# A change to a kernel

A Trainium2 kernel in raw Bass. Each change is traced through the code before it is run; then its result is given, and at the end why.

## The inputs

From the reference program:

~~~python
D_MODEL = 1024
BATCH = 1
SEQ = 1024
DEPTH = 1
N_MIXERS = 3
PLE_DIM = 256
EPS = 1e-6
ATTN_HEADS = 16
ATTN_KV_HEADS = 4
ATTN_HEAD_DIM = 64
WINDOW = 128
ATTN_BLOCK = 128
CONV_WIDTH = 31
SSM_EXPAND = 2
SSM_D_INNER = SSM_EXPAND * D_MODEL
SSM_HEAD_DIM = 64
SSM_HEADS = SSM_D_INNER // SSM_HEAD_DIM
SSM_GROUPS = 8
SSM_STATE = 128
SSM_CONV = 4
SSM_CHUNK = 128
MLP_HIDDEN = 4 * D_MODEL
kernel_name = "hybrid_swa_conformer_ssd_trunk"
~~~

The reference program's inputs, by name, type and shape:

~~~text
x: float32 [1, 1024, 1024]
p: float32 [1, 1, 1024, 256]
mix_norm_g: float32 [1, 1024]
mlp_norm_g: float32 [1, 1024]
ple_norm_g: float32 [1, 1024]
a_wqkv: float32 [1, 1024, 1536]
a_q_norm_g: float32 [1, 64]
a_k_norm_g: float32 [1, 64]
a_sinks: float32 [1, 16]
a_wo: float32 [1, 1024, 1024]
b_w_pw1: float32 [0, 1024, 2048]
b_b_pw1: float32 [0, 2048]
b_w_dw: float32 [0, 31, 1024]
b_b_dw: float32 [0, 1024]
b_ln_g: float32 [0, 1024]
b_ln_b: float32 [0, 1024]
b_w_pw2: float32 [0, 1024, 1024]
b_b_pw2: float32 [0, 1024]
c_w_in: float32 [0, 1024, 6176]
c_w_conv: float32 [0, 4, 4096]
c_b_conv: float32 [0, 4096]
c_dt_bias: float32 [0, 32]
c_A_log: float32 [0, 32]
c_D: float32 [0, 32]
c_norm_g: float32 [0, 2048]
c_w_out: float32 [0, 2048, 1024]
m_w1: float32 [1, 1024, 4096]
m_w2: float32 [1, 4096, 1024]
ple_w_proj: float32 [1, 256, 1024]
ple_w_gate: float32 [1, 1024, 1024]
~~~

## The kernel

This version passes the check below. Parts that the changes do not touch are left out, as marked.

~~~python
from contextlib import ExitStack
import concourse.bass as bass
from concourse import mybir
F32 = mybir.dt.float32
F32R = mybir.dt.float32r
ALU = mybir.AluOpType
ACT = mybir.ActivationFunctionType
AX = mybir.AxisListType
P = 128
BANK = 512
EPS = 1e-6
WO_DVE, WO_POOL = (0, 1, 4, 5, 6, 7), (2, 3)
# ... lines 13 to 30 left out
def trunk_layer(nc, x, p, mix_g, mlp_g, ple_g, wqkv, gq, gk, sinks, wo, w1, w2, w_proj, w_gate, out):
    T, D = x.shape
    HD = gq.shape[0]
    H = sinks.shape[0]
    QKV = wqkv.shape[1]
    KV = (QKV // HD - H) // 2
    G = H // KV
    NB = T // P
    KT = D // P
# ... lines 40 to 44 left out
    assert (KT, NB, G, KV, HD, NG, PT, NC) == (8, 8, 4, 4, 64, 8, 2, 2)
# ... lines 46 to 56 left out
    with ExitStack() as ctx:
        def sem(name):
            return ctx.enter_context(nc.semaphore(name))
# ... lines 60 to 69 left out
        wo_raw = sb("wo_raw", [P, KT, D], F32)
# ... lines 71 to 75 left out
        gain = sb("gain", [P, D], F32)
        ident = sb("ident", [P, P], F32)
        gq_s = sb("gq_s", [P, 1], F32)
# ... lines 79 to 93 left out
        columns = sb("columns", [P, KT + 2], F32)
        mix_col, gq_col, gk_col = columns[:, 0:KT], columns[:, KT:KT + 1], columns[:, KT + 1:KT + 2]
# ... lines 96 to 98 left out
        xT = sb("xT", [P, 2, KT, P], F32R, in_a)
        kn = sb("kn", [P, 2 * KV * HD], F32, in_a)
        qn = sb("qn", [P, H * HD], F32, in_a)
        qT = sb("qT", [P, H, P], F32R, in_a)
        kT = sb("kT", [P, 2, KV, 2, P], F32R, in_a)
        vnext = sb("vnext", [P, KV * HD], F32, in_a)
        vz = sb("vz", [P, 2, 2, (2 * KV + 1) * HD], F32R, in_a)
# ... lines 106 to 114 left out
        uT_f = sb("uT_f", [P, 2, KT, T], F32, first_uT)
        first_uT.close()
        uT = sb("uT", [P, 2, KT, T], F32R, in_b)
# ... lines 118 to 127 left out
        heads = {"k": kn[:], "q0": qn[:, 0:H // 2 * HD], "q8": qn[:, H // 2 * HD:H * HD]}
        wq_q = WA[:].rearrange("p (s k n) -> p s k n", s=2, k=KT)
        wq_kv = WB[:].rearrange("p (s k n) -> p s k n", s=2, k=KT)
        wo_s = WA[:].rearrange("p (s k n) -> p s k n", s=2, k=KT)
        w1_s = WB[:].rearrange("p (s k n) -> p s k n", s=2, k=KT)
        w2_s = WA[:, 0:8192].rearrange("p (s k n) -> p s k n", s=2, k=MT)
        hid = WA[:, 8192:16384].rearrange("p (s k n) -> p s k n", s=2, k=MT)
        g1_s = WA[:, 0:8192].rearrange("p (s k n) -> p s k n", s=2, k=KT)
        wp_s = WA[:, 8192:12288].rearrange("p (s k n) -> p s k n", s=2, k=PT)
        eT = WA[:, 12288:16384].rearrange("p (s k n) -> p s k n", s=2, k=PT)
        pair = [ctx.enter_context(nc.psum_tensor(f"pair{i}", [P, 2, BANK], F32)) for i in range(4)]
        ps = [pair[i // 2][:, i % 2, :] for i in range(8)]
# ... lines 140 to 147 left out
        z_buf = {"z11": xr[:], "z21": RES[:, 4, :], "z12": RES[:, 5, :], "z22": RES[:, 6, :],
                 "m1": RES[:, 7, :], "m2": hn[:], "m5": gain[:]}
# ... lines 150 to 198 left out
            return uT[:, s, 4 * k0 + 2 * which:4 * k0 + 2 * which + 2, n0 * BANK:(n0 + 1) * BANK]
        def unit(t, what):
            return raw2[unit_of[t, what] % R2].rearrange("p (k n) -> p k n", k=2)
        posts = [(j, m, i) for j in range(len(PRODUCTS)) for m in range(4) for i in range(len(PRODUCTS[j][4]))]
        def post_tile(n):
            j, m, i = posts[n]
            r, c, op = PRODUCTS[j][4][i]
            return 4 * r + m, c, op
        def posts_until(j):
            return sum(1 for x in posts if x[0] <= j)
        pv_bank = ps[7]
        proj_bank = {"k": ps[0], "q0": ps[1], "q8": ps[0]}
        score_bank = (ps[2], ps[3])
        pT_bank = (ps[4], ps[5])
        tr_bank = (ps[6], ps[1])
        consts_in = sem("consts_in")
        gain_in = sem("gain_in")
        x_in = sem("x_in")
        row_moved = [sem(f"row_moved{i}") for i in range(8)]
        ring_in = [sem(f"ring_in{i}") for i in range(2)]
        emb_in = sem("emb_in")
        out_done = sem("out_done")
        ident_ready = sem("ident_ready")
        ident_zero = sem("ident_zero")
        half_ready = sem("half_ready")
        zeros_ready = sem("zeros_ready")
        dist_step = sem("dist_step")
        bias_first = sem("bias_first")
        bias_full = sem("bias_full")
        scales_ready = sem("scales_ready")
        w_hi = sem("w_hi")
        w_split = sem("w_split")
        wb_in = [sem(f"wb_in{k}") for k in range(KT)]
        wo_hi = sem("wo_hi")
        wo_lo = sem("wo_lo")
        wo_lo_pool = sem("wo_lo_pool")
        x_squared = sem("x_squared")
        x_var = sem("x_var")
# ... lines 237 to 242 stand in the diff
        xT_hi = sem("xT_hi")
        xT_ready = sem("xT_ready")
        projected = {X: sem(f"{X}_projected") for X in PARTS}
        squared = {X: sem(f"{X}_squared") for X in PARTS}
        summed = {X: sem(f"{X}_summed") for X in PARTS}
        var_ready = {X: sem(f"{X}_var_ready") for X in PARTS}
        rstd_ready = {X: sem(f"{X}_rstd_ready") for X in PARTS}
        normed = {X: sem(f"{X}_normed") for X in PARTS}
        turned = {X: sem(f"{X}_turned") for X in PARTS}
        T_hi = {X: sem(f"{X}_T_hi") for X in PARTS}
        T_ready = {X: sem(f"{X}_T_ready") for X in PARTS}
        k_shifted = sem("k_shifted")
        v_staged = sem("v_staged")
        v_shifted = sem("v_shifted")
        v_hi = sem("v_hi")
        v_ready = sem("v_ready")
        scores_ready = sem("scores_ready")
        biased = sem("biased")
        nmax_ready = sem("nmax_ready")
        sink_placed = sem("sink_placed")
        exps_done = sem("exps_done")
        rden_ready = sem("rden_ready")
        probs_ready = sem("probs_ready")
        probs_turned = sem("probs_turned")
        pT_hi = sem("pT_hi")
        pT_ready = sem("pT_ready")
        pv_done = sem("pv_done")
        attended = sem("attended")
        oT_hi = sem("oT_hi")
        oT_ready = sem("oT_ready")
        wo_half = sem("wo_half")
        xr_in = sem("xr_in")
        h_added = sem("h_added")
        h_squared = sem("h_squared")
        h_var = sem("h_var")
        h_rstd = sem("h_rstd")
        hn_ready = sem("hn_ready")
        uT_done = sem("uT_done")
# ... lines 281 to 338 left out
                    "proj": lambda: wp_s[:, s, k, :]}[kind]()
        def wqkv_in(u):
            return (ring_in[u - 8] if u in (8, 9) else row_moved[u % 10], 16)
        def raw_wqkv(u):
            return (ring[:, u - 8, :] if u in (8, 9) else RES[:, u % 10, :]).rearrange("p (k n) -> p k n", k=2)
        def shaped(raw, like):
            return raw if len(like.shape) == 2 else raw.rearrange("p (k n) -> p k n", k=like.shape[1])
        def pos(r):
            return (r % 2) * 2 + r // 2
        turn_bank = {"q0": ps[1], "q8": ps[6]}
        def q_rows(odd, s):
            return slice(HD, P) if odd != (s == LO) else slice(0, HD)
        def q_heads(X, odd):
            at = 0 if X == "q0" else H // 2
            return slice(at + odd, at + H // 2, 2)
        def out_bank(b, odd, c):
            return ps[6] if isinstance(b, int) and (b, c) == (1, 0) else ps[2 * odd + c]
        def half_done(b, hf):
            if isinstance(b, int) and b < 2:
                return {(0, 0): 1, (1, 0): 2, (0, 1): 3, (1, 1): 4}[b, hf]
            return 2 * b + hf + 1
        def b_banks(odd):
            return (ps[6], ps[7]) if odd else (ps[4], ps[5])
        def d_banks(odd):
            return (ps[2], ps[3]) if odd else (ps[0], ps[1])
        @block.sync
        def _(sp):
            def load_x(b):
                sp.wait_ge(xT_done, 2 * b)
                sp.wait_ge(x_squared, b)
                sp.dma_start(xb[:], x[bass.ds(b * P, P), :]).then_inc(x_in, 16)
            sp.dma_start(xb[:], x[0:P, :]).then_inc(x_in, 16)
            for u in range(U_W1):
                if u >= 10:
                    sp.wait_ge(w_split, u - 10 + 1)
                col = (2 * BANK, 0, BANK)[u // 4]
                sp.dma_start(raw_wqkv(u),
                             rows_of(wqkv, u % 4, col, BANK)).then_inc(*wqkv_in(u))
# ... lines 377 to 383 stand in the diff
                sp.dma_start(wo_raw[:, k, :], wo[k * P:(k + 1) * P, :]).then_inc(wb_in[k], 16)
            def load_residual(b):
                sp.wait_ge(h_added, 2 * b)
                sp.dma_start(xr[:], x[bass.ds(b * P, P), :]).then_inc(xr_in, 16)
            for k in range(4):
                if k >= 2:
                    sp.wait_ge(w_split, U_W1 + k - 1)
                else:
                    sp.wait_ge(w_split, U_W1)
                sp.dma_start(ring[:, k % 2, :].rearrange("p (k n) -> p k n", k=2),
                             rows_of(w1, k, 0, BANK)).then_inc(ring_in[k % 2], 16)
                if k == 1:
                    sp.wait_ge(biased, H * NB)
                    sp.dma_start(xr[:], x[0:P, :]).then_inc(xr_in, 16)
                    load_residual(1)
            def spill_h(b):
                sp.wait_ge(h_added, 2 * b + 2)
                sp.dma_start(h_kept[b], RES[:, b, :]).then_inc(row_moved[b], 16)
            spill_h(0)
            for b in range(2, NB):
                load_residual(b)
                spill_h(b - 1)
            spill_h(NB - 1)
            def load_w1(g):
                for h in range(2):
                    sp.dma_start(raw_w1(g, h), w1[4 * h * P:4 * (h + 1) * P, g * BANK:(g + 1) * BANK]
                                 .rearrange("(k p) n -> p k n", p=P)).then_inc(w1_in[g % 2], 16)
            def spill(z, g):
                sp.dma_start(hid_kept[SPILLED.index(z), g], z_buf[z]).then_inc(spilled[z], 16)
            sp.wait_ge(hn_ready, 4)
            for b in range(4):
                sp.wait_ge(row_moved[b], row_kept(b))
            load_w1(1)
            sp.wait_ge(z_squared, 2)
            spill("z11", 0)
            sp.wait_ge(z_squared, 8)
            spill("z22", 0)
            sp.wait_ge(z_ready, 8)
# ... lines 422 to 465 left out
                    at = g * BANK + r * 2 * P
                    src = w2[at:at + 2 * P, c * BANK:(c + 1) * BANK].rearrange("(k p) n -> p k n", p=P)
                sp.dma_start(unit(t, what), src).then_inc(raw2_in[n % R2], 16)
            for n in range(len(units)):
                load_unit(n)
                if units[n] == (4, 1):
                    load_w2(0)
                    load_w2(1)
                if units[n] == (7, 1):
                    sp.wait_ge(hid_ready, 4)
                    sp.wait_ge(spilled["m1"], 16 * LAST)
                    sp.wait_ge(spilled["m6"], 16 * LAST)
                    sp.wait_ge(spilled["m7"], 16 * LAST)
                    for b in (4, 5, 6, 7, 0, 1, 2, 3):
                        sp.dma_start(RES[:, b, :], h_kept[b]).then_inc(h_back, 16)
                    sp.wait_ge(spilled["m5"], 16 * LAST)
                    sp.dma_start(gain[:], ple_g.partition_broadcast(P)).then_inc(gain_in, 16)
                if units[n] == (9, 1):
                    load_w2(2)
                    load_w2(3)
            sp.wait_ge(op_ready, 2 * STEPS)
            sp.dma_start(emb[:], p.rearrange("(b p) n -> p b n", p=P)).then_inc(emb_in, 16)
            for k in range(4):
                sp.wait_ge(w_split, U_GATE0 + k - 1)
                sp.dma_start(ring[:, k % 2, :].rearrange("p (k n) -> p k n", k=2),
                             rows_of(w_gate, k, 0, BANK)).then_inc(ring_in[k % 2], 16)
            for k in range(PT):
                sp.wait_ge(w_split, U_PROJ + k - 1)
                sp.dma_start(ring[:, k % 2, :], w_proj[k * P:(k + 1) * P, :]).then_inc(ring_in[k % 2], 16)
            for k in range(4):
                sp.wait_ge(w_split, U_GATE1 + k - 1)
                sp.dma_start(ring[:, k % 2, :].rearrange("p (k n) -> p k n", k=2),
                             rows_of(w_gate, k, BANK, BANK)).then_inc(ring_in[k % 2], 16)
            for s in range(NB * NC):
                c, b = s // NB, s % NB
                sp.wait_ge(out_ready, s + 1)
                sp.dma_start(out[b * P:(b + 1) * P, c * BANK:(c + 1) * BANK],
                             RES[:, b, c * BANK:(c + 1) * BANK]).then_inc(out_done, 16)
# ... lines 504 to 510 stand in the diff
            pool.affine_select(out=ident[:], in_=ident[:], compare_op=ALU.not_equal, fill=1.0,
                               base=0, pattern=[[-1, P]], channel_multiplier=1).then_inc(ident_ready, 1)
            pool.wait_ge(half_ready, 1)
            def row_norm(squares, var_sem, rstd_sem, b):
                stand(pool, squares, b + 1)
                pool.tensor_scalar(row_var[:], row_ssq[:], 1.0 / D, EPS, ALU.mult, ALU.add).then_inc(var_sem, 1)
                pool.wait_ge(var_sem, b + 1)
                pool.tensor_tensor(row_rstd[:], row_var[:], half[:, 0:1], ALU.pow).then_inc(rstd_sem, 1)
            def x_norm(b):
                stand(pool, x_squared, b + 1)
                pool.tensor_scalar(row_var[:], row_ssq[:], 1.0 / D, EPS, ALU.mult, ALU.add).then_inc(x_var, 1)
                pool.wait_ge(x_var, b + 1)
                pool.tensor_tensor(row_rstd[:], row_var[:], half[:, 0:1], ALU.pow).then_inc(x_rstd, 1)
                pool.tensor_scalar(row_eps[:], row_var[:], EPS, 1.0, ALU.mult, ALU.mult).then_inc(x_eps, 1)
                stand(pool, x_eps, b + 1)
            def head_norm(X, b):
                stand(pool, summed[X], b + 1)
                pool.tensor_scalar(var[X][:], ssq[X][:], 1.0 / HD, row_eps[:], ALU.mult, ALU.add).then_inc(var_ready[X], 1)
                pool.wait_ge(var_ready[X], b + 1)
                pool.tensor_tensor(rstd[X][:], var[X][:], half[:, 0:NH[X]], ALU.pow).then_inc(rstd_ready[X], 1)
            pool.memset(vz[:].bitcast(F32), 0.0).then_inc(zeros_ready, 1)
            pool.memset(kT[:].bitcast(F32), 0.0).then_inc(zeros_ready, 1)
            pool.iota(dist[:], pattern=[[-1, 2 * P]], base=P, channel_multiplier=1,
                      allow_small_or_imprecise_dtypes=True).then_inc(dist_step, 1)
            pool.wait_ge(dist_step, 1)
            pool.affine_select(out=dist[:], in_=dist[:], compare_op=ALU.is_ge, fill=-1e3 * MASKED,
                               base=P, pattern=[[-1, 2 * P]], channel_multiplier=1).then_inc(dist_step, 1)
            pool.wait_ge(dist_step, 2)
            pool.affine_select(out=dist[:], in_=dist[:], compare_op=ALU.is_ge, fill=-1e3 * MASKED,
                               base=-1, pattern=[[1, 2 * P]], channel_multiplier=-1).then_inc(dist_step, 1)
            pool.wait_ge(dist_step, 3)
            def bias_of(h, cols, ready):
                slope = 2.0 ** (-8.0 * (h + 1) / H)
                pool.tensor_scalar(bias[:, h, cols], dist[:, cols], -slope, 1.0, ALU.mult, ALU.mult).then_inc(ready, 1)
            pool.memset(bias[:, :, 0:P], MASKED).then_inc(bias_first, 1)
            x_norm(0)
            for h in range(H):
                if h == 4:
                    head_norm("k", 0)
# ... lines 550 to 552 left out
            def copy(to, what):
                return pool.tensor_scalar(to, what.bitcast(F32), 1.0, 1.0, ALU.mult, ALU.mult)
# ... lines 555 to 565 left out
            def place_sinks(n, j):
# ... lines 567 to 569 left out
                pool.tensor_scalar(probs[:, i, :, 2 * P], sink[:, G * j:G * j + G], 1.0, 1.0, ALU.mult,
                                   ALU.mult).then_inc(sink_placed, 1)
# ... lines 572 to 617 left out
        def _(act):
            def hi_unit(u, kind, k, free=()):
                for s, v in free:
                    wait(act, s, v)
                if isinstance(u, int) and u < U_W1:
                    act.wait_ge(mix_ready, 1)
                    act.wait_ge(wqkv_in(u)[0], 16 * (u // 10 + 1))
                    for i in range(2):
                        last_half = nc.scalar.activation(split_to(kind, k, HI)[:, i, :], raw_wqkv(u)[:, i, :], ACT.Copy,
                                                         scale=mix_col[:, 2 * k + i:2 * k + i + 1])
# ... lines 628 to 647 left out
            def part_squares(X, b):
# ... lines 649 to 660 left out
                cols = NH[X] * HD
                nc.scalar.activation(kn[:, 0:cols], proj_bank[X][:, 0:cols], ACT.Square).then_inc(squared[X], 1)
            def stage_v(b):
# ... lines 664 to 666 left out
                nc.scalar.activation(vnext[:], ps[0][:, KV * HD:2 * KV * HD], ACT.Copy,
                                     scale=row_rstd[:]).then_inc(v_staged, 1)
            def values(slot, s):
                return vz[:, slot, s, HD:(2 * KV + 1) * HD].rearrange("p (v a d) -> p v a d", v=KV, a=2)[:, :, 0, :]
# ... lines 671 to 677 left out
            def k_hi_part(b):
# ... lines 679 to 682 left out
                nc.scalar.activation(kT[:, HI, :, 1, :], ps[6][:].rearrange("p (a n) -> p a n", a=KV),
                                     ACT.Copy, scale=gk_col).then_inc(T_hi["k"], 1)
            def q_hi_part(X, b, odd):
# ... lines 686 to 688 left out
                nc.scalar.activation(qT[rows, q_heads(X, odd), :], turn_bank[X][rows, :].rearrange("p (a n) -> p a n", a=G),
                                     ACT.Copy, scale=gq_s[rows, :]).then_inc(T_hi[X], 1)
            def exps(n, j):
# ... lines 692 to 694 left out
                for r in range(G):
                    row = probs[:, i, r, 0:2 * P + 1]
                    ex = nc.scalar.activation(row, row, ACT.Exp, bias=nmax[:, i, r:r + 1],
# ... lines 698 to 745 left out
                        q_hi_part("q0", n + 1, 1)
                    if last:
                        last_part(n, j)
                        continue
                    if j == 1:
                        q_hi_part("q8", n, 0)
                        q_hi_part("q8", n, 1)
                    exps(n, j)
                    if j == 1 and not last:
                        part_squares("q0", n + 1)
                    if j == 2 and not last:
                        part_squares("k", n + 1)
                        stage_v(n + 1)
                    if j == 3 and not last:
                        k_hi_part(n + 1)
                    if not (first and j < 2):
                        attention_out(*before(n, j, 2))
                    if not (first and j < 1):
                        pT_hi_part(t - 1)
                    if j == 1:
                        v_hi_part(n)
                    if j == 0 and not last:
                        x_squares(n + 1)
                    if isinstance(n, int) and n == NB - 2 and j == 1:
                        oT_hi_half(0, 0)
                        oT_hi_half(0, 1)
            def oT_hi_half(b, hf):
                if isinstance(b, int) and b < 3:
                    act.wait_ge(xT_done, 2 * NB)
                    act.wait_ge(x_squared, NB)
                    act.wait_ge(attended, GROUPS * (b + 1))
                else:
                    act.wait_ge(attended, NB * GROUPS)
                if isinstance(b, int):
                    if b > 0:
                        act.wait_ge(wo_half, half_done(b - 1, hf))
                else:
                    act.wait_ge(wo_half, 2 * b + (hf - 1))
                src = RES[:].rearrange("p b n -> p (b n)")[:, bass.ds(b * D + hf * BANK, BANK)]
# ... lines 785 to 793 stand in the diff
            xT_hi_half(0, 1)
            hi_unit(0, "kv", 0)
            hi_unit(1, "kv", 1)
            hi_unit(2, "kv", 2)
            hi_unit(3, "kv", 3)
            x_squares(0)
            hi_unit(4, "q0", 0)
            hi_unit(5, "q0", 1)
            part_squares("k", 0)
            stage_v(0)
            hi_unit(6, "q0", 2)
            hi_unit(7, "q0", 3)
            act.wait_ge(scales_ready, 1)
            k_hi_part(0)
            hi_unit(8, "q8", 0)
            hi_unit(9, "q8", 1)
            part_squares("q0", 0)
            hi_unit(10, "q8", 2)
            hi_unit(11, "q8", 3)
            q_hi_part("q0", 0, 0)
            q_hi_part("q0", 0, 1)
            body(0, first=True)
            with act.Fori(1, NB - 2) as n:
                body(n)
            body(NB - 2)
            body(NB - 1, last=True)
            attention_out(NB - 1, GROUPS - 2)
            pT_hi_part(NB * GROUPS - 1)
            oT_hi_half(1, 1)
            oT_hi_half(2, 0)
            attention_out(NB - 1, GROUPS - 1)
            oT_hi_half(2, 1)
            def h_squares(b, summed_sem, base, bb):
                act.wait_ge(attended, NB * GROUPS)
                wait(act, uT_done, 2 * bb)
                stand(act, summed_sem, base + 2 * b + 2)
                src = RES[:].rearrange("p b n -> p (b n)")[:, bass.ds(b * D, D)]
                nc.scalar.activation(hn[:], src, ACT.Square, accum_out=row_ssq[:]).then_inc(h_squared, 1)
# ... lines 832 to 854 left out
            def relu(i):
# ... lines 856 to 861 left out
                nc.scalar.activation(z_of(i), ps[i % 4][:], ACT.Relu).then_inc(z_relu, 1)
# ... lines 863 to 968 left out
            def gate(s):
# ... lines 970 to 973 left out
                nc.scalar.activation(sig[:, s % 2, :], ps[4 + s % 2][:], ACT.Sigmoid).then_inc(sig_ready, 1)
# ... lines 975 to 977 left out
            for q in range(4):
                act.wait_ge(emb_turned, q + 1)
                act.wait_ge(w2_done, 2 * NB)
                nc.scalar.activation(eT[:, HI, q // 2, (q % 2) * BANK:(q % 2 + 1) * BANK], ps[q][:],
# ... lines 982 to 989 left out
        def _(dve):
            def lo_unit(u, kind, k):
# ... lines 992 to 994 left out
                if isinstance(u, int) and u < U_W1:
                    for i in range(2):
                        last_half = nc.vector.scalar_tensor_tensor(
                            out=dst[:, i, :], in0=raw_wqkv(u)[:, i, :], scalar=mix_col[:, 2 * k + i:2 * k + i + 1],
                            in1=top[:, i, :].bitcast(F32), op0=ALU.mult, op1=ALU.subtract)
# ... lines 1000 to 1007 left out
            def head_sums(X, b):
                dve.wait_ge(squared[X], b + 1)
                cols = NH[X] * HD
                nc.vector.tensor_reduce(ssq[X][:], kn[:, 0:cols].rearrange("p (h d) -> p h d", d=HD), AX.X,
                                        ALU.add).then_inc(summed[X], 1)
            def head_scale(X, b):
# ... lines 1014 to 1016 left out
                cols = NH[X] * HD
                if X != "k":
                    wait(dve, turned[X], b)
                    nc.vector.tensor_tensor(
                        heads[X].rearrange("p (h d) -> p h d", d=HD),
                        proj_bank[X][:, 0:cols].rearrange("p (h d) -> p h d", d=HD),
                        rstd[X][:].unsqueeze(2).to_broadcast([P, NH[X], HD]), ALU.mult).then_inc(normed[X], 1)
                    return
                nc.vector.tensor_tensor(
                    heads[X].rearrange("p (h a d) -> p h a d", a=2, d=HD),
                    proj_bank[X][:, 0:cols].rearrange("p (h d) -> p h d", d=HD).unsqueeze(2)
                    .to_broadcast([P, NH[X], 2, HD]),
                    rstd[X][:].unsqueeze(2).unsqueeze(3).to_broadcast([P, NH[X], 2, HD]), ALU.mult
                ).then_inc(normed[X], 1)
            def k_lo_part(b):
                dve.wait_ge(T_hi["k"], b + 1)
                nc.vector.scalar_tensor_tensor(
                    out=kT[:, LO, :, 1, :], in0=ps[6][:].rearrange("p (a n) -> p a n", a=KV),
                    scalar=gk_col, in1=kT[:, HI, :, 1, :].bitcast(F32), op0=ALU.mult,
                    op1=ALU.subtract).then_inc(T_ready["k"], 1)
            def q_lo_part(X, b, odd):
                high, low = q_rows(odd, HI), q_rows(odd, LO)
                dve.wait_ge(T_hi[X], 2 * b + (1 + odd))
                nc.vector.scalar_tensor_tensor(
                    out=qT[low, q_heads(X, odd), :], in0=turn_bank[X][high, :].rearrange("p (a n) -> p a n", a=G),
                    scalar=gq_s[high, :], in1=qT[high, q_heads(X, odd), :].bitcast(F32), op0=ALU.mult,
                    op1=ALU.subtract).then_inc(T_ready[X], 1)
            def v_lo_part(b):
                def values(s):
                    return vz[:, 1, s, HD:(2 * KV + 1) * HD].rearrange("p (v a d) -> p v a d", v=KV, a=2)[:, :, 0, :]
# ... lines 1047 to 1049 left out
            def add_bias(n, j, first):
# ... lines 1051 to 1064 left out
                nc.vector.scalar_tensor_tensor(out=nmax[:, i, :], in0=rmax[:, i, :], scalar=-1.0,
                                               in1=nsink[:, G * j:G * j + G], op0=ALU.mult,
# ... lines 1067 to 1071 left out
            def scale_probs(n, j):
                t, i = 4 * n + j, j % 2
                dve.wait_ge(rden_ready, t + 1)
                for r in range(G):
                    ts = nc.vector.tensor_scalar(probs[:, i, r, 0:2 * P], probs[:, i, r, 0:2 * P], rden[:, i, r:r + 1],
                                                 None, ALU.mult)
# ... lines 1078 to 1118 left out
                    if j == 0:
                        head_sums("q8", n)
                    add_bias(n, j, first)
                    if j == 0:
                        if not last:
                            xT_lo_half(n + 1, 0)
                            xT_lo_half(n + 1, 1)
                        head_scale("q8", n)
                    if j == 1:
                        q_lo_part("q8", n, 0)
                        q_lo_part("q8", n, 1)
                    if j == 2:
                        if isinstance(n, int) and n == NB - 2:
                            oT_lo_half(0, 0)
                            oT_lo_half(0, 1)
                        if not last:
                            head_sums("k", n + 1)
                            head_scale("q0", n + 1)
                            head_scale("k", n + 1)
                    if j == 3 and not last:
                        q_lo_part("q0", n + 1, 0)
                        q_lo_part("q0", n + 1, 1)
                    invert(n, j)
                    if j == 1 and not last:
                        head_sums("q0", n + 1)
                    scale_probs(n, j)
                    if j == 3 and not last:
                        k_lo_part(n + 1)
                    if not (first and j < 1):
                        pT_lo_part(t - 1)
                    if j == 1:
                        v_lo_part(n)
            flat = RES[:].rearrange("p b n -> p (b n)")
            def wo_lo_unit(k):
                dve.wait_ge(wo_hi, k + 1)
                nc.vector.tensor_tensor(wo_s[:, LO, k, :], wo_raw[:, k, :], wo_s[:, HI, k, :].bitcast(F32),
                                        ALU.subtract).then_inc(wo_lo, 1)
            def oT_lo_half(b, hf):
                dve.wait_ge(oT_hi, 2 * b + (hf + 1))
# ... lines 1158 to 1169 stand in the diff
            lo_unit(4, "q0", 0)
            lo_unit(5, "q0", 1)
            head_sums("k", 0)
            lo_unit(6, "q0", 2)
            head_scale("k", 0)
            lo_unit(7, "q0", 3)
            k_lo_part(0)
            lo_unit(8, "q8", 0)
            head_sums("q0", 0)
            lo_unit(9, "q8", 1)
            lo_unit(10, "q8", 2)
            head_scale("q0", 0)
            lo_unit(11, "q8", 3)
            dve.wait_ge(consts_in, 16)
            nc.vector.tensor_scalar(nsink[:], sink[:], -1.0, None, ALU.mult)
            q_lo_part("q0", 0, 0)
            q_lo_part("q0", 0, 1)
            body(0, first=True)
            with dve.Fori(1, NB - 2) as n:
                body(n)
            body(NB - 2)
            body(NB - 1, last=True)
            pT_lo_part(NB * GROUPS - 1)
            oT_lo_half(1, 1)
            def add_attention(b, odd):
                dve.wait_ge(wo_half, half_done(b, 1))
                dve.wait_ge(xr_in, 16 * b + 16)
                dve.wait_ge(oT_ready, 2 * b + 2)
                for c in range(NC):
# ... lines 1199 to 1205 stand in the diff
            def uT_lo_part(b, bb, banks):
                for hf in range(2):
                    dve.wait_ge(uT_hi, 2 * bb + (hf + 1))
                    nc.vector.tensor_tensor(uT[:, LO, 4 * hf:4 * hf + 4, bass.ds(b * P, P)],
                                            banks[hf][:].rearrange("p (k n) -> p k n", k=4),
                                            uT[:, HI, 4 * hf:4 * hf + 4, bass.ds(b * P, P)].bitcast(F32),
                                            ALU.subtract).then_inc(uT_ready, 1)
            def step(b, odd, last=False):
                if not last:
                    oT_lo_half(b + 1, 0)
                    oT_lo_half(b + 1, 1)
                add_attention(b, odd)
                uT_lo_part(b - 2, b - 2, b_banks(odd))
                h_norm(b - 1, b - 1, 2)
            add_attention(0, False)
            oT_lo_half(2, 0)
            oT_lo_half(2, 1)
            h_norm(0, 0, 2)
            add_attention(1, True)
            for k in range(2):
                lo_unit(U_W1 + k, "w1", k)
            step(2, False)
            with dve.Fori(0, (NB - 4) // 2) as i:
                step(2 * i + 3, True)
                step(2 * i + 4, False)
            for k in range(2, 4):
                lo_unit(U_W1 + k, "w1", k)
            step(NB - 1, True, last=True)
            def square(i):
                dve.wait_ge(z_relu, i + 1)
                nc.vector.tensor_tensor(z_of(i), ps[i % 4][:], z_of(i), ALU.mult).then_inc(z_squared, 1)
            def u(s, khalf, thalf):
                return u_quadrant(s, khalf, thalf).bitcast(F32)
            def t1_first():
                dve.wait_ge(wo_half, 2 * NB)
                dve.wait_ge(uT_ready, 2 * NB)
                nc.vector.tensor_tensor(tsum[T1], u(HI, 0, 1), u(HI, 0, 0), ALU.subtract).then_inc(t_step, 1)
            def t1_second():
# ... lines 1244 to 1301 left out
            def join_chains(q):
# ... lines 1303 to 1309 left out
                if name == "z21":
                    dve.wait_ge(z_clipped, g)
                    nc.vector.tensor_tensor(buf, y[:], buf, ALU.mult).then_inc(zq_ready, 1)
# ... lines 1313 to 1320 left out
            def square_joined(q):
# ... lines 1322 to 1327 left out
                nc.vector.scalar_tensor_tensor(out=buf, in0=buf, scalar=0.0, in1=buf, op0=ALU.max,
                                               op1=ALU.mult).then_inc(zq_ready, 1)
# ... lines 1330 to 1432 left out
            def post(n):
# ... lines 1434 to 1441 left out
                bank = ps[4 * (posts[n][0] % 2) + posts[n][1]]
# ... lines 1443 to 1457 left out
            def add_group(b, c):
# ... lines 1459 to 1462 left out
                nc.vector.tensor_tensor(RES[:, b, cols], ps[4 + a % 4][:], RES[:, b, cols],
# ... lines 1464 to 1472 left out
            def add_gated(s):
# ... lines 1474 to 1477 left out
                nc.vector.tensor_tensor(sig[:, s % 2, :], ps[6 + s % 2][:], sig[:, s % 2, :],
                                        ALU.mult).then_inc(gated, 1)
# ... lines 1480 to 1483 left out
            for q in range(4):
                cols = slice((q % 2) * BANK, (q % 2 + 1) * BANK)
                dve.wait_ge(eT_hi, q + 1)
                nc.vector.tensor_tensor(eT[:, LO, q // 2, cols], ps[q][:], eT[:, HI, q // 2, cols].bitcast(F32),
# ... lines 1488 to 1497 left out
        def _(pe):
            def turn_x(b):
# ... lines 1500 to 1503 left out
                for hf in range(2):
                    for k in range(4):
                        kt = 4 * hf + k
                        mm = nc.tensor.transpose(tr_bank[hf][:, k * P:(k + 1) * P], xb[:, kt * P:(kt + 1) * P], ident[:])
                    mm.then_inc(xT_done, 1)
            def project(X, b, first_block=False, kts=range(KT)):
# ... lines 1510 to 1515 left out
                for kt in kts:
                    if first_block and kt % 2 == 0:
                        pe.wait_ge(w_split, 4 * PARTS.index(X) + kt // 2 + 1)
                    for i, (s, m) in enumerate(PASSES):
                        mm = nc.tensor.matmul(proj_bank[X][:], xT[:, s, kt, :], w[:, m, kt, at:at + BANK],
                                              start=(kt == 0 and i == 0), stop=(kt == KT - 1 and i == 2))
                if kts[-1] == KT - 1:
                    mm.then_inc(projected[X], 1)
            def turn_k(b):
# ... lines 1525 to 1529 left out
                for v in range(KV):
                    mm = nc.tensor.transpose(ps[6][:, v * P:(v + 1) * P], kn[:, v * P:(v + 1) * P], ident[:])
                mm.then_inc(turned["k"], 1)
            def turn_q(X, b, after_x=True):
# ... lines 1534 to 1538 left out
                for a in range(4):
                    mm = nc.tensor.transpose(turn_bank[X][:, a * P:(a + 1) * P],
                                             heads[X][:, a * P:(a + 1) * P], ident[:])
# ... lines 1542 to 1554 left out
            def turn_probs(n, j):
# ... lines 1556 to 1558 left out
                for kt in range(2):
                    for r in range(G):
                        mm = nc.tensor.transpose(pT_bank[kt][:, pos(r) * P:(pos(r) + 1) * P],
                                                 probs[:, j % 2, r, kt * P:(kt + 1) * P], ident[:])
                    mm.then_inc(probs_turned, 1)
            def weigh_values(n, j):
# ... lines 1565 to 1569 left out
                for kt in range(2):
                    for s, m in PASSES:
                        for odd in range(2):
                            at = 2 * HD * j + (0 if odd else HD)
                            mm = nc.tensor.matmul(pv_bank[:, 0:2 * P], vz[:, kt, s, at:at + 2 * HD],
# ... lines 1575 to 1580 left out
            def body(n, first=False, last=False):
                for j in range(GROUPS):
# ... lines 1583 to 1587 left out
                    if j == 1:
# ... lines 1589 to 1591 left out
                        if not last:
                            project("q0", n + 1, kts=range(5, KT))
# ... lines 1594 to 1596 left out
                    if j == 3 and not last:
                        turn_q("q0", n + 1)
                        project("q8", n + 1, kts=range(KT) if isinstance(n, int) and n == NB - 2 else Q8_HEAD)
                        turn_k(n + 1)
                    if last and j == 1:
                        project_out(0, False, ks=range(0, 2))
                    if last and j == 2:
                        project_out(0, False, ks=range(2, 3))
                    if last and j == 3:
                        project_out(1, True, ks=range(0, 4), cs=range(0, 1))
                    if not (first and j < 2):
                        weigh_values(*before(n, j, 2))
                    if last and j == 2:
                        project_out(0, False, ks=range(3, 4))
                    if not (first and j < 1):
                        turn_probs(*before(n, j, 1))
            def project_out(b, odd, ks=range(KT), cs=range(NC)):
                if isinstance(b, int) and b == 0:
                    pe.wait_ge(normed["q8"], NB)
                    pe.wait_ge(T_ready["q0"], 2 * NB)
                if isinstance(b, int) and b == 1 and 0 in cs:
                    pe.wait_ge(T_ready["q8"], 2 * NB)
                if isinstance(b, int) and b == 1 and 1 in cs:
                    pe.wait_ge(biased, H * NB)
                wait(pe, h_added, 2 * b - 2)
                for k in ks:
                    hf = k // 4
                    if k == ks[0] or k == 4:
                        pe.wait_ge(oT_ready, 2 * b + (hf + 1))
                    if isinstance(b, int) and b < 2:
                        if k in WO_DVE:
                            pe.wait_ge(wo_lo, WO_DVE.index(k) + 1)
                        else:
                            pe.wait_ge(wo_lo_pool, WO_POOL.index(k) + 1)
                    for c in cs:
                        for i, (s, m) in enumerate(PASSES):
                            mm = nc.tensor.matmul(out_bank(b, odd, c)[:], oT[:, hf, s, k % 4 * P:(k % 4 + 1) * P],
                                                  wo_s[:, m, k, c * BANK:(c + 1) * BANK],
                                                  start=(k == 0 and i == 0), stop=(k == KT - 1 and i == 2))
                    if k % 4 == 3 and NC - 1 in cs:
                        mm.then_inc(wo_half, 1)
            def warm_up(count):
# ... lines 1639 to 1651 stand in the diff
            project("q0", 0, first_block=True, kts=range(6, KT))
            project("q8", 0, first_block=True, kts=Q8_HEAD)
            turn_q("q0", 0)
            body(0, first=True)
            with pe.Fori(1, NB - 2) as n:
                body(n)
            body(NB - 2)
            body(NB - 1, last=True)
            project_out(1, True, ks=range(0, 4), cs=range(1, NC))
            weigh_values(NB - 1, GROUPS - 2)
            turn_probs(NB - 1, GROUPS - 1)
            project_out(0, False, ks=range(4, KT))
            weigh_values(NB - 1, GROUPS - 1)
            project_out(1, True, ks=range(4, KT))
            def turn_h(b, bb, banks):
                pe.wait_ge(hn_ready, bb + 1)
                if isinstance(bb, int) and bb < 2:
                    pe.wait_ge(pT_ready, 2 * NB * GROUPS)
                    pe.wait_ge(attended, NB * GROUPS)
                wait(pe, uT_ready, 2 * bb - 2)
                for hf in range(2):
                    for k in range(4):
                        kt = 4 * hf + k
                        mm = nc.tensor.transpose(banks[hf][:, k * P:(k + 1) * P], hn[:, kt * P:(kt + 1) * P], ident[:])
                    mm.then_inc(uT_done, 1)
            def step(b, odd):
                project_out(b, odd)
                turn_h(b - 2, b - 2, b_banks(odd))
            step(2, False)
            step(3, True)
            with pe.Fori(0, (NB - 4) // 2) as i:
                step(2 * i + 4, False)
                step(2 * i + 5, True)
            for i in range(2 * MT):
                th, m = i // MT, i % MT
                if i == 0:
                    pe.wait_ge(w_split, U_W2)
                    pe.wait_ge(h_added, 2 * NB - 2)
# ... lines 1690 to 1695 left out
                for kt in range(KT):
                    for q, (s, r) in enumerate(PASSES):
                        mm = nc.tensor.matmul(ps[i % 4][:], w1_s[:, s, kt, m * P:(m + 1) * P],
                                              uT[:, r, kt, th * BANK:(th + 1) * BANK],
                                              start=(kt == 0 and q == 0), stop=(kt == KT - 1 and q == 2))
# ... lines 1701 to 1741 left out
            def contract(t):
# ... lines 1743 to 1749 left out
                for m in range(4):
                    for k in range(2):
                        for n, (s, r) in enumerate(PASSES):
                            mm = nc.tensor.matmul(ps[4 * (j % 2) + m][:], operand(t, 0, s)[:, k, m * P:(m + 1) * P],
# ... lines 1754 to 1758 left out
            for b in range(NB):
# ... lines 1760 to 1763 left out
                for c in range(NC):
                    a = 2 * b + c
                    wait(pe, h_summed, a - 3)
                    for k in range(MT):
                        for q, (s, r) in enumerate(PASSES):
                            mm = nc.tensor.matmul(ps[4 + a % 4][:], hid[:, s, k, b * P:(b + 1) * P],
# ... lines 1770 to 1775 left out
            def gate(s):
# ... lines 1777 to 1786 left out
                for kt in range(KT):
                    for q, (u, m) in enumerate(PASSES):
                        mm = nc.tensor.matmul(ps[4 + s % 2][:], uT[:, u, kt, b * P:(b + 1) * P], w[:, m, kt, :],
                                              start=(kt == 0 and q == 0), stop=(kt == KT - 1 and q == 2))
                mm.then_inc(gate_done, 1)
            def embed(s):
# ... lines 1793 to 1797 left out
                for k in range(PT):
                    for q, (u, m) in enumerate(PASSES):
                        mm = nc.tensor.matmul(ps[6 + s % 2][:], eT[:, u, k, b * P:(b + 1) * P],
# ... lines 1801 to 1808 left out
            for q in range(4):
                for i in range(4):
                    b = (q % 2) * 4 + i
                    mm = nc.tensor.transpose(ps[q][:, i * P:(i + 1) * P], emb[:, b, (q // 2) * P:(q // 2 + 1) * P],
                                             ident[:])
# ... lines 1814 to 1839 left out
~~~

## The check

Each version is built for the chip and then run in the instruction-level simulator with its race detector on. The run must end, and the outputs must be finite and agree with the reference within bounds. A version can fail by a data race, a semaphore race, a deadlock, NaN or inf, wrong values, a read of memory that it has not written, or a refusal by the build. The simulator fills memory that was never written with NaN and refuses most reads of bytes that still belong to an earlier tile. The race detector takes semaphore waits and drains, with what follows from them, as order. Queue order serves between TensorE's matmuls and transposes, except in the row-tile case below; on another engine it does not order a compute instruction's write after an earlier compute instruction's read, whatever the distance. It also counts as data races, when nothing orders them, two engines on one PSUM bank and 32-partition quadrant, reads included; two matmuls from different row tiles of one tiling mode into one bank and quadrant; and two Pool instructions in which different Q7 cores both read or both write the same 16 partitions, the cores being counted from each operand's start partition. A wait on an engine's compute instruction covers its earlier compute instructions. Most reads of SBUF or PSUM bytes last written under another tensor's name are refused, padding included.

## Change 1, to the kernel above

~~~diff
--- before.py
+++ after.py
@@ -237,6 +237,7 @@
         x_rstd = sem("x_rstd")
         x_eps = sem("x_eps")
         gain_zero = sem("gain_zero")
+        heads_in = sem("heads_in")
         mix_turned = sem("mix_turned")
         mix_ready = sem("mix_ready")
         xT_done = sem("xT_done")
@@ -377,7 +378,7 @@
             sp.dma_start(sink[:], sinks.partition_broadcast(P)).then_inc(consts_in, 16)
             with sp.Fori(1, NB) as b:
                 load_x(b)
-            sp.wait_ge(mix_ready, 1)
+            sp.wait_ge(mix_ready, 2)
             sp.dma_start(gain[:], mlp_g.partition_broadcast(P)).then_inc(gain_in, 16)
             sp.wait_ge(projected["k"], NB)
             for k in range(KT):
@@ -504,7 +505,7 @@
             sp.wait_ge(out_done, 16 * NB * NC)
         @block.gpsimd
         def _(pool):
-            pool.memset(gain[:, 0:P], 0.0).then_inc(gain_zero, 1)
+            pool.memset(gain[:, 0:2 * P], 0.0).then_inc(gain_zero, 1)
             pool.memset(half[:], -0.5).then_inc(half_ready, 1)
             pool.memset(ident[:], 0.0).then_inc(ident_zero, 1)
             pool.wait_ge(ident_zero, 1)
@@ -785,9 +786,9 @@
                 nc.scalar.activation(oT[:, hf, HI, :], src, ACT.Copy).then_inc(oT_hi, 1)
             act.wait_ge(gain_zero, 1)
             act.dma_start(gain[0:KT, 0:P], mix_g.rearrange("(k p) -> k p", p=P)).then_inc(gain_in, 16)
-            for row, g in ((KT, gq), (KT + 1, gk)):
-                act.dma_start(gain[row:row + 1, 0:P].rearrange("a (r d) -> a r d", r=2),
-                              g.partition_broadcast(2).unsqueeze(0)).then_inc(gain_in, 16)
+            for row, g in ((0, gq), (1, gk)):
+                act.dma_start(gain[row:row + 1, P:2 * P].rearrange("a (r d) -> a r d", r=2),
+                              g.partition_broadcast(2).unsqueeze(0)).then_inc(heads_in, 16)
             act.wait_ge(half_ready, 1)
             nc.scalar.activation(warm[:], half[:, 0:1], ACT.Exp)
             xT_hi_half(0, 0)
@@ -1158,12 +1159,14 @@
                 nc.vector.tensor_tensor(oT[:, hf, LO, :], flat[:, bass.ds(b * D + hf * BANK, BANK)],
                                         oT[:, hf, HI, :].bitcast(F32), ALU.subtract).then_inc(oT_ready, 1)
             dve.wait_ge(mix_turned, 1)
-            nc.vector.tensor_scalar(columns[:], ps[3][:, 0:KT + 2], 1.0, None, ALU.mult).then_inc(mix_ready, 1)
-            dve.wait_ge(mix_ready, 1)
-            nc.vector.tensor_scalar(gq_s[:], gq_col, HD ** -0.5, None, ALU.mult).then_inc(scales_ready, 1)
+            nc.vector.tensor_scalar(mix_col, ps[3][:, 0:KT], 1.0, None, ALU.mult).then_inc(mix_ready, 1)
             xT_lo_half(0, 0)
             xT_lo_half(0, 1)
             lo_unit(0, "kv", 0)
+            dve.wait_ge(mix_turned, 2)
+            nc.vector.tensor_scalar(columns[:, KT:KT + 2], ps[5][:, 0:2], 1.0, None, ALU.mult).then_inc(mix_ready, 1)
+            dve.wait_ge(mix_ready, 2)
+            nc.vector.tensor_scalar(gq_s[:], gq_col, HD ** -0.5, None, ALU.mult).then_inc(scales_ready, 1)
             lo_unit(1, "kv", 1)
             lo_unit(2, "kv", 2)
             lo_unit(3, "kv", 3)
@@ -1199,7 +1202,7 @@
                     nc.vector.tensor_tensor(flat[:, bass.ds(b * D + c * BANK, BANK)], out_bank(b, odd, c)[:],
                                             xr[:, c * BANK:(c + 1) * BANK], ALU.add).then_inc(h_added, 1)
             def h_norm(b, bb, gains):
-                dve.wait_ge(gain_in, 16 * (gains + 2))
+                dve.wait_ge(gain_in, 16 * gains)
                 dve.wait_ge(h_rstd, bb + 1)
                 nc.vector.scalar_tensor_tensor(out=hn[:], in0=flat[:, bass.ds(b * D, D)], scalar=row_rstd[:],
                                                in1=gain[:], op0=ALU.mult, op1=ALU.mult).then_inc(hn_ready, 1)
@@ -1639,13 +1642,17 @@
                 pe.wait_ge(ident_ready, 1)
                 for _ in range(count):
                     nc.tensor.transpose(ps[2][:, 0:P], ident[:], ident[:])
-            def turn_mix():
-                pe.wait_ge(gain_in, 16 * 3)
-                nc.tensor.transpose(ps[3][:, 0:P], gain[:, 0:P], ident[:]).then_inc(mix_turned, 1)
+            def turn_small(i):
+                if i == 0:
+                    pe.wait_ge(gain_in, 16)
+                else:
+                    pe.wait_ge(heads_in, 32)
+                nc.tensor.transpose(ps[3 + 2 * i][:, 0:P], gain[:, i * P:(i + 1) * P], ident[:]).then_inc(mix_turned, 1)
             warm_up(WARM_UP // 3)
-            turn_mix()
             turn_x(0)
+            turn_small(0)
             warm_up(WARM_UP // 3)
+            turn_small(1)
             project("k", 0, first_block=True)
             project("q0", 0, first_block=True, kts=range(0, 6))
             turn_k(0)
~~~

### Trace

1. The hunks in order.
 - A new semaphore `heads_in`.
 - SP waits `mix_ready` 2 instead of 1 before loading `mlp_g` into `gain`.
 - Pool clears `gain[:, 0:2 * P]` instead of 128 columns.
 - On ACT, gq and gk go to `gain` rows 0 and 1, columns 128 to 255, counted on `heads_in`; mix_g stays in rows 0 to 7, columns 0 to 127.
 - DVE writes `mix_col` from ps[3]. After `lo_unit(0)` it writes `columns[:, 8:10]` from ps[5], then `gq_s`.
 - `h_norm` waits 16 * gains instead of 16 * (gains + 2).
 - PE runs `turn_x(0)`, `turn_small(0)`, warm-up, `turn_small(1)`. The second small transpose goes to ps[5].

2. Does each transpose read only written bytes of `gain`? The memset covers all 128 partitions and columns 0 to 255 in one instruction, 1 KiB per partition inside a 4 KiB row. ACT passes `act.wait_ge(gain_zero, 1)` before all three DMAs. PE waits `gain_in` 16 for the mix DMA and `heads_in` 32 for the two head DMAs. Each wait carries the memset behind it, and all writes use the name `gain`. For `turn_small(0)` only columns 0 to 127 are read, and the head DMAs write 128 to 255, so an unfinished head DMA does not overlap that read.

3. Can either DMA wait pass early? A DMA's completion is worth 16, and the Trainium skill's DMA page warns that two DMAs in flight on one semaphore can fill each other's count. `heads_in` has exactly two contributors, 32 in all, and the wait asks for 32, so both have landed. `gain_in` at 16 has the mix DMA alone. SP's `mlp_g` load, also on `gain_in`, sits behind `sp.wait_ge(mix_ready, 2)`. That follows DVE's `mix_turned` 2, which follows PE's wait on `gain_in` 16. The increments are ordered.

4. `gain_in` totals: mix 16, mlp 32, ple 48. `h_norm(0, 0, 2)` and `step`'s `h_norm(b - 1, b - 1, 2)` now wait 32. Before, mix, gq and gk made 48 and mlp made 64 = 16 * (2 + 2). For 2 the new formula equals the new total. A third gain set would be 48 under the same formula, matching the ple load. The ple-stage call is in left-out lines; the function's formula is what serves it.

5. Is the reload of `gain` safe against both transposes? `mix_ready` reaches 2 only from DVE's copy out of ps[5], which comes after `dve.wait_ge(mix_turned, 2)`. PE increments `mix_turned` on the transposes themselves, and matmuls complete in program order. Both reads of `gain` and all three small DMAs are therefore ahead of the SP DMA.

6. Values. The transpose puts row k of columns 0 to 127 in ps[3][:, k], so `mix_col` column k holds mix_g[k*128 + p], k = 0..7. The second puts row 0 (gq twice) in ps[5][:, 0] and row 1 (gk twice) in ps[5][:, 1]. `columns[:, KT:KT + 2]` receives them in that order, so `gq_col` = column 8 and `gk_col` = column 9 are right. The remaining rows are zeros. All operands are fp32; the transpose output is fp32 in PSUM, and DVE takes one PSUM input. The DMAs write SBUF only, at a single starting partition each.

7. The removed `dve.wait_ge(mix_ready, 1)` stood between the write of `mix_col` and later DVE reads. The Vector page of the Trainium skill warns that a same-engine read after write is not made safe by DRAIN. Is `lo_unit(0)` now exposed? It reads `scalar=mix_col[...]` and `in1=top`, where `top` is ACT's high half. ACT writes that in `hi_unit(0)` after `act.wait_ge(mix_ready, 1)`. The wait of `lo_unit` on ACT is in left-out lines 992 to 994, but the data it subtracts is ACT's output, so it must order itself after `hi_unit`. Through it the chain is DVE write, `mix_ready` 1, ACT, `w_hi`, DVE read. The gap closes transitively.

8. Readers of the head gains. ACT's `k_hi_part(0)` follows `act.wait_ge(scales_ready, 1)`; `scales_ready` is raised after DVE waited `mix_ready` 2, so both `gk_col` and `gq_s` are covered. `q_hi_part` is later on ACT. On DVE, `gq_s` is computed after `dve.wait_ge(mix_ready, 2)`, which covers `gq_col`, and `k_lo_part(0)` is after that same wait. `q_lo_part` waits for `T_hi` from ACT, itself past `scales_ready`. ACT's `hi_unit` calls need only `mix_col`, for which 1 suffices. The two `mix_ready` increments come from DVE in order, so the wait for 1 cannot be met by the second first.

9. PSUM banks. Before `body(0)`, besides the small transposes into ps[3] and ps[5], the PE writes ps[2] (warm-up), ps[6] and ps[1] (`tr_bank`), ps[0] and ps[1] (projections), ps[6] (`turn_k`) and ps[1] (`turn_q`). Does DVE's read of ps[5] meet another engine? ps[5] is `pT_bank[1]`, first written by `turn_probs(0, 0)`. That transposes `probs`, which DVE scales long after the ps[5] copy, so the PE's dependence on DVE's result covers the read. ps[3] is read by DVE while PE may be in ps[2], a different 2 KiB bank. Scores reach ps[3] only with q and k operands that DVE's later low halves complete. The ps[5] copy is behind the transpose by `mix_turned` 2.

10. Does moving `turn_x(0)` forward form a cycle? PE: `ident_ready`, then `x_in` from SP's first DMA, then `gain_in` 16, then `heads_in` 32. ACT issues its DMAs after only `gain_zero`, before `xT_hi_half(0, 0)`. DVE waits `mix_turned` 1, raises `mix_ready` 1, then takes the xT halves and `lo_unit(0)`, which need ACT's `xT_hi` and `hi_unit(0)`; these need `xT_done` and `mix_ready` 1, both raised. Then DVE waits `mix_turned` 2, for which PE needs no DVE result. `project("k", 0)` comes after `turn_small(1)` and waits on `w_split`, but nothing before `turn_small(1)` does. PE's printed waits there are all on loads and Pool. ACT's `hi_unit(1)` to `hi_unit(5)` may run ahead without DVE's second copy; `scales_ready`, for which ACT waits later, DVE raises after `lo_unit(0)`. SP reaches the `mix_ready` 2 wait only after loads that need ACT and PE progress, none of which needs the mlp gain. No cycle closes. The waits within `turn_x` are left out; for b = 0 it was already issued before any projection.

11. The new semaphore adds one to the printed set; the total cannot be counted because lines 281 to 338 are left out, but one name is a small growth. No SBUF or PSUM tensor grows.

12. Weighing: counts, values, banks and order all close. The riskiest new access is `lo_unit(0)`'s read of `mix_col` on DVE without a direct wait, closed by `act.wait_ge(mix_ready, 1)` in `hi_unit` and the ACT result it consumes. Next is the transpose of `gain` into ps[5] against the SP overwrite of `gain`, closed by `sp.wait_ge(mix_ready, 2)`. The forecast is a pass, with residual doubt in the left-out waits.

Verdict before the run: it passes the check (chance of passing: 91 in 100).

### Result

The version passed the check. It also gave the right result on a Trainium2 chip.

## Why change 1 passed

A near version failed with a semaphore race:

~~~text
SemaphoreRace: PE (I-4441) waits for semaphore $101 gain_in >= 16, which can be met by Activation (I-897) (incremented it to 16) and also by Activation (I-899) (incremented it to 48): on hardware the wait may pass after either.
~~~

From that version to this one:

~~~diff
--- before.py
+++ after.py
@@ -238,4 +238,5 @@
         x_eps = sem("x_eps")
         gain_zero = sem("gain_zero")
+        heads_in = sem("heads_in")
         mix_turned = sem("mix_turned")
         mix_ready = sem("mix_ready")
@@ -788,5 +789,5 @@
             for row, g in ((0, gq), (1, gk)):
                 act.dma_start(gain[row:row + 1, P:2 * P].rearrange("a (r d) -> a r d", r=2),
-                              g.partition_broadcast(2).unsqueeze(0)).then_inc(gain_in, 16)
+                              g.partition_broadcast(2).unsqueeze(0)).then_inc(heads_in, 16)
             act.wait_ge(half_ready, 1)
             nc.scalar.activation(warm[:], half[:, 0:1], ACT.Exp)
@@ -1164,5 +1165,5 @@
             lo_unit(0, "kv", 0)
             dve.wait_ge(mix_turned, 2)
-            nc.vector.tensor_scalar(columns[:, KT:KT + 2], ps[3][:, P:P + 2], 1.0, None, ALU.mult).then_inc(mix_ready, 1)
+            nc.vector.tensor_scalar(columns[:, KT:KT + 2], ps[5][:, 0:2], 1.0, None, ALU.mult).then_inc(mix_ready, 1)
             dve.wait_ge(mix_ready, 2)
             nc.vector.tensor_scalar(gq_s[:], gq_col, HD ** -0.5, None, ALU.mult).then_inc(scales_ready, 1)
@@ -1202,5 +1203,5 @@
                                             xr[:, c * BANK:(c + 1) * BANK], ALU.add).then_inc(h_added, 1)
             def h_norm(b, bb, gains):
-                dve.wait_ge(gain_in, 16 * (gains + 2))
+                dve.wait_ge(gain_in, 16 * gains)
                 dve.wait_ge(h_rstd, bb + 1)
                 nc.vector.scalar_tensor_tensor(out=hn[:], in0=flat[:, bass.ds(b * D, D)], scalar=row_rstd[:],
@@ -1643,6 +1644,9 @@
                     nc.tensor.transpose(ps[2][:, 0:P], ident[:], ident[:])
             def turn_small(i):
-                pe.wait_ge(gain_in, 16 * (1 + 2 * i))
-                nc.tensor.transpose(ps[3][:, i * P:(i + 1) * P], gain[:, i * P:(i + 1) * P], ident[:]).then_inc(mix_turned, 1)
+                if i == 0:
+                    pe.wait_ge(gain_in, 16)
+                else:
+                    pe.wait_ge(heads_in, 32)
+                nc.tensor.transpose(ps[3 + 2 * i][:, 0:P], gain[:, i * P:(i + 1) * P], ident[:]).then_inc(mix_turned, 1)
             warm_up(WARM_UP // 3)
             turn_x(0)
~~~

The riskiest place is PE's early wait for mix_g. `turn_small(0)` waits `gain_in >= 16` while ACT has three DMAs in flight. Here only the mix_g DMA can raise `gain_in` at that point. gq and gk count on `heads_in`, and SP's mlp_g load stands behind `sp.wait_ge(mix_ready, 2)`, itself downstream of that PE wait. `heads_in` is waited for at 32, its full total, so both head DMAs have landed.

In the near version all three ACT DMAs incremented `gain_in`, 48 in all, and PE waited for 16. The message names that pair: Activation (I-897), which brings it to 16, and Activation (I-899), which brings it to 48. The DMA page of the Trainium skill states the rule: two DMAs in flight on one semaphore can fill each other's count, so an intermediate value does not say whose data landed. The original kernel waited only for the full `16 * 3` there, which protected the shared semaphore.

The near version also put its second transpose in ps[3] while DVE could read `mix_col`'s source from ps[3]. That collision likely existed, but the message does not name it. Its absence here rests on ps[5], another bank.

The trace in hindsight. The forecast was right. Step 3 decided it: "`gain_in` at 16 has the mix DMA alone" is the point at which the near version failed.

Step 9 has one false phrase: "first written by `turn_probs(0, 0)`". ps[5] is first written by `turn_small(1)`; `turn_probs(0, 0)` is the next printed writer. The ordering argument survives.

Step 7 rested on left-out lines of `lo_unit` and `hi_unit`; its `w_hi` link is a guess. Step 10 leaned on unprinted waits in `turn_x`, step 11 on an unprinted semaphore total. The simulator pass settles these doubts for the check. The correct chip result separately shows one good run. Step 12 ranked the `mix_col` read first, although the partial wait on `gain_in` was the riskier place.

To carry over. When a change splits one full-count DMA wait into an earlier partial wait, list every DMA on that semaphore whose increment the wait does not count and which is ordered neither after the wait nor after the increments that it counts, and for each such DMA require the full total or a separate semaphore.
